# A change to a kernel

A Trainium2 kernel in raw Bass. Each change is traced through the code before it is run; then its result is given, and at the end why.

## The inputs

From the reference program:

~~~python
D_MODEL = 1024
BATCH = 1
SEQ = 128
DEPTH = 2
DEC_BATCH = 1
DEC_SEQ = 512
PAST_LEN = 128
GRID_W = 64
HEAD_DIM = 64
N_HEADS = D_MODEL // HEAD_DIM
H_RET = N_HEADS // 2
H_NA = N_HEADS - H_RET
RET_DK = HEAD_DIM
RET_DV = HEAD_DIM
RET_CHUNK = 128
WIN_R = 8
WIN_C = 16
NA_QB = 16
NA_KBW = NA_QB + WIN_C
NA_NCB = GRID_W // NA_QB
MLA_HEADS = N_HEADS
MLA_Q_LORA = 384
MLA_KV_LORA = 256
MLA_NOPE = 64
MLA_ROPE = 32
MLA_V = 64
MLA_SCALE = (MLA_NOPE + MLA_ROPE) ** -0.5
ROPE_BASE = 10000.0
D_FF = 4 * D_MODEL
Q_BLOCK = 128
N_A_LAYERS = (DEPTH + 1) // 2
N_C_LAYERS = DEPTH // 2
EPS = 1e-6
NEG_INF = -1e30
AC_IN = 2 * H_RET * RET_DK + 2 * H_RET * RET_DV + 3 * H_NA * HEAD_DIM
AC_OUT = H_RET * RET_DV + H_NA * HEAD_DIM
C_IN = MLA_Q_LORA + MLA_KV_LORA + MLA_ROPE
kernel_name = 'hybrid_retention_na_mla_flow_step'
~~~

The reference program's inputs, by name, type and shape:

~~~text
x_prompt: float32 [1, 128, 1024]
x_sample: float32 [1, 512, 1024]
state_ret_fwd: float32 [1, 1, 8, 64, 64]
state_ret_bwd: float32 [1, 1, 8, 64, 64]
cache_na_k: float32 [1, 1, 8, 128, 64]
cache_na_v: float32 [1, 1, 8, 128, 64]
cache_mla_ckv: float32 [1, 1, 128, 256]
cache_mla_kpe: float32 [1, 1, 128, 32]
c: float32 [1, 1024]
c_ctx: float32 [1024]
w_ada: float32 [2, 1024, 6144]
b_ada: float32 [2, 6144]
norm_gains: float32 [2, 4, 1024]
w_mlp_in: float32 [2, 1024, 4096]
w_mlp_out: float32 [2, 4096, 1024]
w_in_ac: float32 [1, 1024, 3584]
w_out_ac: float32 [1, 1024, 1024]
ret_decay_fwd: float32 [1, 8]
ret_decay_bwd: float32 [1, 8]
na_rpb: float32 [1, 8, 15, 31]
w_in_c: float32 [1, 1024, 672]
mla_q_norm: float32 [1, 384]
mla_kv_norm: float32 [1, 256]
w_uq: float32 [1, 384, 1536]
w_uk: float32 [1, 256, 1024]
w_uv: float32 [1, 256, 1024]
w_out_c: float32 [1, 1024, 1024]
~~~

## The kernel

This version passes the check below. Parts that the changes do not touch are left out, as marked.

~~~python
from contextlib import ExitStack
import concourse.bass as bass
from concourse import mybir
F32 = mybir.dt.float32
F32R = mybir.dt.float32r
ALU = mybir.AluOpType
ACT = mybir.ActivationFunctionType
AX = mybir.AxisListType
P = 128
D = 1024
KD = D // P
TL, TC = 512, 128
T = TL + TC
NP = 128
HALF = T // 2
ROWS, GRID_W = 8, 64
BLK = P // ROWS
NB = TL // P
HD = 64
NH = 8
NH_MLA = 16
KW = 32
NKEY = KW * ROWS
RPB_R, RPB_C = 15, 31
KQ, KKV = 3, 2
ROPE = 32
DFF = 4096
CH = 8
NCH = DFF // (CH * P)
# ... lines 30 to 33 left out
STAGE = 4
PIECE = 1024
SHIFT1, SCALE1, GATE1, SHIFT2, SCALE2, GATE2 = range(6)
A1, G1, A2, G2 = range(4)
ROW_GAIN, ROW_C, ROW_CTX, ROW_QN, ROW_KVN, VROWS = 0, 64, 72, 80, 83, 85
# ... lines 39 to 106 left out
    slots, before, after = [], [], []
    free, last = {}, -1
# ... lines 109 to 145 left out
UNIT_AT = first_of(UNITS)
# ... lines 147 to 156 left out
ADA = {}
MOD_NO = {"in0": 0, "in0m": 1, "in1": 2, "in1m": 3}
# ... lines 159 to 163 left out
ROUGH_AT = {0: (1, 2), 1: (1, 3), 2: (1, 4), 3: (1, 5), 4: (1, 6), 5: (1, 7), 8: (2, 0), 9: (2, 1)}
ROUGH_BANK = [7 if a % 2 and a >= 15 else 0 for a in range(4 * NH_MLA)]
SWAP = [c ^ 1 for c in range(ROPE)]
# ... lines 167 to 173 stand in the diff
OPS = 2 * KD
IN_C = (3, 4, 5, 0, 1, 2)
GROUPS = tuple((0, j) for j in range(4, 12)) + tuple((1, j) for j in range(12))
G_AC, G_MLP0, G_ALL = 6, 18, 20
ACC = 3
HALVES = (((0, HALF, 0),), ((HALF, TL, 0), (TL, T, 1)))
V_BANKS = (4, 3, 5, 6, 7)
# ... lines 181 to 186 left out
def ada_plan(layer):
    n, end = OPS * (G_AC if layer == 0 else G_MLP0), OPS * (G_MLP0 if layer == 0 else G_ALL)
    units = [(name, u) for name, c in mlp_stages(layer) for u in range(16 if c == NCH - 1 and name[0] == "d" else 8)]
    rate = {f"up{layer}0": 0, f"down{layer}0": 0, f"up{layer}0b": 0, f"down{layer}0b": 2}
    ops, steps = {}, {}
# ... lines 192 to 202 left out
def build(nc, i, o):
    top = ExitStack()
    with top:
        def sem(name):
            return top.enter_context(nc.semaphore(name))
        def sb(name, shape, dt=F32, stack=top):
            return stack.enter_context(nc.sbuf_tensor(name, shape, dt))
        def lay(offset, *rows):
            with ExitStack() as s:
                if offset:
                    sb(f"pad{len(pads)}", [P, offset * 256], stack=s)
                    pads.append(offset)
                return [sb(name, shape, dt, s) for name, shape, dt in rows]
        pads = []
        ps = top.enter_context(nc.psum_tensor("ps", [P, 8, 512], F32))
# ... lines 218 to 223 left out
        def pair(g, rows=slice(0, P)):
            b = first_bank(g)
            return ps[rows, b:b + 2, 0:HALF]
        def single(g, rows=slice(0, P)):
            return ps[rows, first_bank(g), 0:HALF]
        def half(s):
            return slice(HALF * s, HALF * (s + 1))
# ... lines 231 to 233 left out
        ident = sb("ident", [P, P])
        ones = sb("ones", [P, P])
        gnb = sb("gnb", [P, P])
        vecT = sb("vecT", [P, VROWS])
        badaT = sb("badaT", [P, 2, 48])
        mod = sb("mod", [P, 2, 48, 2])
        coef = sb("coef", [P, 2, 4, KD, 2])
        csil, cexp = sb("csil", [P, KD, 2]), sb("cexp", [P, 16])
        dec, lg, kpos, kdec = sb("dec", [P, 16]), sb("lg", [P, 8, 16]), sb("kpos", [P, 2]), sb("kdec", [P, 2, NH])
        rstd = sb("rstd", [P, T])
# ... lines 244 to 246 left out
        lgp, vmean, smean = sb("lgp", [P, 2, PAIRS]), sb("vmean", [P, 5, NH]), sb("smean", [P, NH])
        nt = sb("nt", [P, 2, T])
        stage = sb("stage", [P, STAGE, PIECE])
# ... lines 250 to 258 stand in the diff
        ada_rows = [rstd[:, 0:GRP]] * (G_AC // 2) + [nt[:, 0, 0:GRP]] * ((G_ALL - G_AC) // 2)
        oT, kn, nv, state, fin, kd, rvc, kT, gate, rv = lay(
            0, ("oT", [P, KD, T], F32), ("kn", [P, PAIRS, T + NP], F32), ("nv", [P, 5, 512], F32),
            ("state", [P, PAIRS, 2, HD], F32), ("fin", [P, NH, HD], F32), ("kd", [P, 2, 2, P], F32),
            ("rvc", [P, 512], F32), ("kT", [P, PAIRS, T], F32), ("gate", [P, PAIRS, T], F32), ("rv", [P, 5, 512], F32))
        [dmat] = lay(80, ("dmat", [P, 4, 1024], F32))
        hA_hi, hA_lo, dist = lay(94, ("hA_hi", [P, KD, T], F32R), ("hA_lo", [P, KD, T], F32R), ("dist", [P, 1024], F32))
        tpos, sd, sdc = lay(110, ("tpos", [P, 2, TL], F32), ("sd", [P, 2, 2, 512], F32), ("sdc", [P, 2, P], F32))
# ... lines 267 to 269 left out
        bias, mask, pA, pTA, kpast, vpast, nvs, smA, gnr = lay(
# ... lines 271 to 303 left out
        part_a = [nt[:, 1, 0:TL], rstd[:, 0:TL]]
        part_b = [sq[:, 0, 0:TL], sq[:, 1, 0:TL]]
        inv = nt[:, 0, 0:TL]
        [o8] = lay(40, ("o8", [P, KD, 2 * (T + NP)], F32R))
        xN, gy = lay(20, ("xN", [P, KD, T], F32), ("gy", [P, KD, HALF], F32))
# ... lines 309 to 315 stand in the diff
        ret_in, na_in, na_bias_in, mla_in = sem("ret_in"), sem("na_in"), sem("na_bias_in"), sem("mla_in")
        state_in = sem("state_in")
        rpb_in = sem("rpb_in")
# ... lines 319 to 321 left out
        filled, rows_t, rows_out, x_t, x_out = [sem(n) for n in ("filled", "rows_t", "rows_out", "x_t", "x_out")]
        c_exp, c_ready = sem("c_exp"), sem("c_ready")
        ada_done, modrow_done, mod_t, mod_out = [sem(n) for n in ("ada_done", "modrow_done", "mod_t", "mod_out")]
# ... lines 325 to 327 left out
        sq_done, added, sums_done, root_done, rs_ready, rstd_done = [
            [sem(f"{n}{s}") for s in range(2)]
            for n in ("sq_done", "added", "sums_done", "root_done", "rs_ready", "rstd_done")]
        x_done, h_full, h_hi_done, h_lo_done = [
            [sem(f"{n}{s}") for s in range(2)] for n in ("x_done", "h_full", "h_hi_done", "h_lo_done")]
# ... lines 333 to 358 left out
        class Chain:
            def __init__(self, engine, name):
                self.engine, self.sem, self.n, self.at = engine, sem(name), 0, 0
            def link(self, instruction):
                self.n += 1
                instruction.then_inc(self.sem, 1)
                self.engine.wait_ge(self.sem, self.at + self.n)
# ... lines 366 to 395 left out
                layer, c = int(name[4]), int(name[5])
                return mlp_out[layer][:, CH * c:CH * (c + 1), P * j:P * (j + 1)]
            return mats[name][:, :, P * j:P * (j + 1)]
# ... lines 399 to 408 stand in the diff
        def piece_width(n):
            for name, k in PIECES:
                if PIECE_AT[name] <= n < PIECE_AT[name] + k:
# ... lines 412 to 433 left out
        def act_split(act, n):
            if n >= PIECE_AT["end"]:
                return
            width = piece_width(n)
            act.wait_ge(w_in[n % STAGE], 16 * loads_until(n))
            if BEFORE[n] is not None:
                used, count = piece_done(BEFORE[n])
                act.wait_ge(used, count)
            nc.scalar.activation(hi_place(n)[:, 0:width], stage[:, n % STAGE, 0:width], ACT.Copy)\
                .then_inc(w_hi_done, 1)
        def dve_split(dve, n):
            if n >= PIECE_AT["end"]:
                return
            width = piece_width(n)
            dve.wait_ge(w_hi_done, n + 1)
            nc.vector.tensor_tensor(lo_place(n)[:, 0:width], stage[:, n % STAGE, 0:width],
                                    hi_place(n)[:, 0:width].bitcast(F32), ALU.subtract).then_inc(w_lo_done, 1)
# ... lines 451 to 463 left out
        def result_parts(k, s, y):
            first, w = 40 * s, 24 if s else 40
# ... lines 466 to 477 left out
        def _(sp):
            def load_piece(name, j):
                n = PIECE_AT[name] + j
                src = piece_source(name, j)
                if n >= STAGE:
                    sp.wait_ge(w_lo_done, n - STAGE + 1)
                dst = stage[:, n % STAGE, 0:piece_width(n)].rearrange("p (k m) -> p k m", k=src.shape[1])
                sp.dma_start(dst, src).then_inc(w_in[n % STAGE], 16)
            def load_queries(j):
                n = PIECE_AT["uq"] + j
                sp.wait_ge(w_lo_done, n - STAGE + 1)
                heads = mats["uq"].rearrange("p k (h c) -> p k h c", c=P)
                dst = stage[:, n % STAGE, 0:KQ * 2 * P].rearrange("p (k e m) -> p k e m", k=KQ, e=2)
                for e in range(2):
                    kind, at = UQ_UNITS[2 * j + e]
                    for k in range(KQ):
                        src = heads[:, k, 2 * at:2 * at + 2, 0:64] if kind == "n" else heads[:, k, 4 * at:4 * at + 4, 64:96]
                        to = dst[:, k, e, :].rearrange("p (h c) -> p h c", c=64 if kind == "n" else ROPE)
                        load = sp.dma_start(to, src)
                        load.then_inc(w_in[n % STAGE], 16)
            def turned_query(g):
                sp.wait_ge(q_turned, g + 1)
                for a in range(4):
                    rows = slice(ROPE * a, ROPE * (a + 1))
                    sp.dma_start(qm[64:96, 4 * g + a, :], turned_place(g)[rows]).then_inc(qrope_done, 16)
                    sp.dma_start(qm[96:P, 4 * g + a, :], plain_place(g)[rows]).then_inc(qrope_done, 16)
# ... lines 504 to 506 left out
            def load_slab(m):
# ... lines 508 to 511 left out
                src = i["w_ada"][layer].rearrange("(k p) m -> p k m", p=P)
                sp.dma_start(slab_place(m), src[:, k:k + SLAB_K, GRP * group:GRP * (group + 1)])\
                    .then_inc(slab_in[m % 2], 16)
            def load_mlp(layer):
                ops, _ = ADA[layer]
                for name, _ in mlp_stages(layer):
                    for j in range(dict(PIECES)[name]):
                        load_piece(name, j)
# ... lines 520 to 524 left out
                                load_slab(o // (2 * SLAB_K))
            def table_rows():
                rpb = i["na_rpb"][0]
# ... lines 528 to 533 stand in the diff
            sp.dma_start(vrow[0:64, :], i["norm_gains"].rearrange("l g (k p) -> (l g k) p", p=P)).then_inc(rows_in, 16)
            sp.dma_start(vrow[ROW_QN:ROW_QN + KQ, :], i["mla_q_norm"][0].rearrange("(k p) -> k p", p=P))\
                .then_inc(rows_in, 16)
# ... lines 537 to 557 stand in the diff
                    load_piece(name, j)
                    while n < SLABS * G_AC and n <= 1 + 5 * (PIECE_AT[name] + j - 5) // 8:
                        load_slab(n)
# ... lines 561 to 623 left out
            for a, b in ((0, 4), (4, 7), (7, 8)):
                sp.wait_ge(y_out, b)
                cols = slice(P * a, P * b)
                sp.dma_start(o["y_sample"][0, :, cols].rearrange("(b p) d -> p b d", p=P), ytok[:, 0:NB, cols])\
                    .then_inc(stored, 16)
                sp.dma_start(o["y_prompt"][0, :, cols], ytok[:, NB, cols]).then_inc(stored, 16)
            sp.wait_ge(stored, 16 * 12)
        @block.tensor
        def _(pe):
            mm = nc.tensor.matmul
            def free_pair(g):
                if g == UNIT_AT["uq"] + 2:
                    return
                back = 3 if UNIT_AT["uq"] + 3 <= g < UNIT_AT["out1"] else 2
# ... lines 638 to 643 left out
            def unit(name, u, k_tiles, m, x_hi, x_lo, ready=None, base=0, wide=None, beside=None, part=None):
# ... lines 645 to 649 left out
                hi, lo = [w[:, 0:k_tiles * wide].rearrange("p (k m) -> p k m", k=k_tiles)[:, :, base:base + m]
                          for w in (hi_place(n), lo_place(n))]
                for j, k in enumerate(range(k_tiles)):
# ... lines 653 to 656 left out
                    for s in halves:
                        out = ps[0:m, first_bank(g) + (s if only is None else 0), 0:HALF]
                        xh, xl = [(x[k] if isinstance(x, list) else x[:, k, :])[:, half(s)] for x in (x_hi, x_lo)]
# ... lines 660 to 664 left out
            def unit_pair(name, u, k_tiles, m, x_hi, x_lo, ready):
# ... lines 666 to 669 left out
                for k in range(k_tiles):
                    ready(k, k)
                    for e in range(2):
                        g, s = UNIT_AT[name] + u + e, unit_tile(name, u + e)[1]
                        hi, lo = [w[:, 0:k_tiles * m].rearrange("p (k m) -> p k m", k=k_tiles)[:, k]
                                  for w in (hi_place(n[e]), lo_place(n[e]))]
                        out = ps[0:m, first_bank(g), 0:HALF]
                        xh, xl = [(x[k] if isinstance(x, list) else x[:, k, :])[:, half(s)] for x in (x_hi, x_lo)]
                        mm(out, lo, xh, start=k == 0, stop=False)
                        mm(out, hi, xl, start=False, stop=False)
# ... lines 680 to 698 stand in the diff
                            last.then_inc(unit_done, 1)
            def sum_squares(name, s):
                at, n, out = NORM_AT[name], NORM_K[name], sums_at(name, s)
# ... lines 702 to 704 left out
                mm(out, ones[:], rstd[:, half(s)], start=True, stop=False)
# ... lines 706 to 709 left out
            def h_ready(name, s):
                return lambda k, j: pe.wait_ge(h_lo_done[s], KD * MOD_NO[name] + k + 1)
            def sum_rows(p, bank):
                pe.wait_ge(ada_acc, 2 * OPS * (p + 1))
                if p:
                    pe.wait_ge(mod_out, ADA_START + p)
# ... lines 716 to 719 left out
            def turn_rows(p, bank):
                pe.wait_ge(row_out, p + 1)
                for j in range(4):
                    last = nc.tensor.transpose(ps[:, bank, P * j:P * (j + 1)], ada_rows[p][:, P * j:P * (j + 1)], ident[:])
                last.then_inc(row_t, 1)
            pe.wait_ge(const_in, 16)
            pe.wait_ge(filled, 5)
# ... lines 727 to 750 stand in the diff
                    to = out[:, 0:ROWS * (cols.stop - cols.start)].rearrange("p (c r) -> p r c", r=ROWS)[:, 2 * b:2 * b + 2, :]
# ... lines 752 to 782 stand in the diff
                    turn_rows(turns_at_unit[j], 6)
                if j == 19:
                    pe.wait_ge(act_evac, EVAC[18][0])
                if j in sums_at_unit:
                    sum_rows(sums_at_unit[j], 1 if j == 19 else 6)
            pe.wait_ge(mod_out, ADA_START + 2)
            for part in range(2):
                for j in range(4):
                    n = PIECE_AT["rv"] + 4 * part + j
                    pe.wait_ge(w_lo_done, n + 1)
                    for b in range(5):
# ... lines 794 to 797 left out
                        for kk in range(2):
                            k = 2 * j + kk
                            xh, xl = [x[:, k, P * b:P * (b + 1)] for x in (hA_hi, hA_lo)]
# ... lines 801 to 810 left out
            def ret_scores(m, kt):
                if m or kt > 1:
                    pe.wait_ge(sd_done, NB * m + kt - 1)
                for e in range(2):
                    rows = slice(64 * e, 64 * e + 64)
# ... lines 816 to 818 left out
            def ret_context(m):
                if m:
                    pe.wait_ge(ret_out, m)
                for e in range(2):
                    rows = slice(64 * e, 64 * e + 64)
                    mm(ps[:, 6 + e, 0:P], kT[rows, m, TL:T], oT[rows, m, TL:T], start=True, stop=True)
                nc.tensor.transpose(ps[:, 6, P:2 * P], kT[:, m, TL:T], ident[:]).then_inc(ctx_done, 1)
# ... lines 826 to 832 left out
            def ret_end(m):
                pe.wait_ge(qe_done, m + 1)
                pe.wait_ge(state_done, 1)
                for s in range(2):
                    for e in range(2):
                        rows = slice(64 * e, 64 * e + 64)
# ... lines 839 to 860 left out
            pe.wait_ge(mod_out, ADA_START + G_AC // 2)
# ... lines 862 to 887 left out
            def na_scores(t):
# ... lines 889 to 891 left out
                for e in range(2):
                    rows, out = slice(64 * e, 64 * e + 64), ps[:, 2 * (t % 2) + e, :]
# ... lines 894 to 898 left out
                if b < NB:
                    for e in range(2):
                        rows, out = slice(64 * e, 64 * e + 64), ps[:, 2 * (t % 2) + e, :]
# ... lines 902 to 1225 left out
        def _(act):
            chain = Chain(act, "act_chain")
            f = nc.scalar.activation
            def square(name, s, k, src):
# ... lines 1230 to 1235 left out
                f(dst, src, ACT.Square).then_inc(sq_done[s], 1)
# ... lines 1237 to 1241 left out
            def operand(name, s, k):
                layer, which, shift = MODULATED[name]
                place, out = norm_place(name, s, k), hA_hi if name == "in0" else hM_hi
                act.wait_ge(h_full[s], KD * MOD_NO[name] + k + 1)
                if s == 0:
                    f(out[:, k, half(0)], place, ACT.Identity, bias=mod[:, layer, 8 * shift + k, 0:1])\
                        .then_inc(h_hi_done[0], 1)
                    return
                if name not in AFFINE_NO:
                    for a, b, g in HALVES[1]:
                        last = f(out[:, k, a:b], place[:, a - HALF:b - HALF], ACT.Identity,
                                 bias=mod[:, layer, 8 * shift + k, g:g + 1])
                    last.then_inc(h_hi_done[1], 1)
                    return
                for a, b, g in HALVES[1]:
                    part = place[:, a - HALF:b - HALF]
                    last = f(part, part, ACT.Identity, scale=coef[:, layer, which, k, g:g + 1],
                             bias=mod[:, layer, 8 * shift + k, g:g + 1])
                last.then_inc(affine_done, 1)
                act.wait_ge(affine_done, KD * AFFINE_NO[name] + k + 1)
                f(out[:, k, half(1)], place, ACT.Copy).then_inc(h_hi_done[1], 1)
# ... lines 1263 to 1277 left out
            def operands_beside(x_name, s, at, tiles):
                for k in tiles.get(at, ()):
                    operand(x_name, s, k)
            def split(name, u):
                for n in split_after(UNIT_AT[name] + u):
                    act_split(act, n)
            act.wait_ge(rows_out, 1)
            f(cexp[:], vecT[:, ROW_C:ROW_C + 16], ACT.Exp, scale=-1.0).then_inc(c_exp, 1)
            def token_squares(b):
                dst = (sq, nt)[b % 2][:].rearrange("p n t -> p (n t)")[:, 0:D]
                chain.link(f(dst, xtok[:, b, :], ACT.Square, accum_out=rs[:, 1, b:b + 1]))
# ... lines 1289 to 1314 stand in the diff
            for j in range(20):
                if j == 1 or j > 3:
                    act_split(act, 5 if j == 1 else j + 2)
# ... lines 1318 to 1343 left out
            def head_decays(h):
# ... lines 1345 to 1353 left out
                f(back_place(h), two(dist[:]), ACT.Exp, scale=back_lg[:, h:h + 1]).then_inc(d_exp, 1)
# ... lines 1355 to 1362 left out
            act.wait_ge(dist_in, 16)
# ... lines 1364 to 1411 left out
            def gn_root_step():
                act.wait_ge(gn_var, PAIRS)
                f(gnr[:, 0:5 * PAIRS, :].rearrange("p n h -> p (n h)"), ps[:, 6, 448:448 + 10 * PAIRS], ACT.Sqrt, bias=eps[:]).then_inc(gn_root, 1)
# ... lines 1415 to 1449 left out
            def up(name, u, v):
# ... lines 1451 to 1457 left out
                else:
                    f(r32[:, v % 2, cols], single(g), ACT.Relu).then_inc(act_evac, 1)
# ... lines 1460 to 1462 left out
                f(h2_hi[:, j, cols], r32[:, v % 2, cols], ACT.Square).then_inc(h2_hi_done, 1)
            def project_out(layer):
                name, y_name, x_name = f"out{layer}", f"y{layer}a", f"in{layer}m"
                for u in range(16):
# ... lines 1467 to 1472 left out
                    f(yT[:, j, half(s)], single(g), ACT.Copy).then_inc(act_evac, 1)
# ... lines 1474 to 1606 left out
            for m in range(8):
# ... lines 1608 to 1610 left out
                for s in range(2):
                    src = ps[64 * s:64 * s + 64, first_bank(g):first_bank(g) + 2, 0:384]
# ... lines 1613 to 1662 left out
            f(ident_r, ident[:], ACT.Copy).then_inc(pe_rows, 1)
# ... lines 1664 to 1701 left out
            for k in range(KD):
                act.wait_ge(y_t, k + 1)
                src = ps[:, 2 * (k % 2):2 * (k % 2) + 2, :].rearrange("p n c -> p (n c)")[:, 0:T]
                f(ytok[:, :, P * k:P * (k + 1)], src.rearrange("p (b f) -> p b f", b=5), ACT.Copy).then_inc(y_out, 1)
        @block.vector
        def _(dve):
            chain = Chain(dve, "dve_chain")
            link = chain.link
            tt, ts, stt = nc.vector.tensor_tensor, nc.vector.tensor_scalar, nc.vector.scalar_tensor_tensor
            def root(name, s):
                no = NORM_NO[name]
                dve.wait_ge(root_done[s], no + 1)
                nc.vector.reciprocal(spread(name, s), spread(name, s)).then_inc(rstd_done[s], 1)
            def residual(name, layer, which, r, s, k):
                first, cols = KD * r, half(s)
                dve.wait_ge(rstd_done[s], NORM_NO[name] + 1)
                if k >= 4:
                    dve.wait_ge(x_done[s], first + k - 3)
                place = norm_place(name, s, k)
                for a, b, g in HALVES[s]:
                    part = slice(a - HALF * s, b - HALF * s)
                    last = stt(place[:, part], yT[:, k, a:b], coef[:, layer, which, k, g:g + 1],
                               spread(name, s)[:, part], ALU.mult, ALU.mult)
                link(last)
                tt(xT[:, k, cols], xT[:, k, cols], place, ALU.add).then_inc(x_done[s], 1)
# ... lines 1727 to 1734 stand in the diff
                elif name not in AFFINE_NO:
                    for a, b, g in HALVES[1]:
                        part = slice(a - HALF, b - HALF)
                        last = stt(place[:, part], x[:, part], coef[:, layer, which, k, g:g + 1],
                                   spread(name, 1)[:, part], ALU.mult, ALU.mult)
                else:
                    last = tt(place, x, spread(name, 1), ALU.mult)
                last.then_inc(h_full[s], 1)
            def low(name, s, k):
                layer, _, shift = MODULATED[name]
                dve.wait_ge(h_hi_done[s], KD * MOD_NO[name] + k + 1)
                place, (hi, lo) = norm_place(name, s, k), (hA_hi, hA_lo) if name == "in0" else (hM_hi, hM_lo)
                hi, lo = hi[:, k, half(s)].bitcast(F32), lo[:, k, half(s)]
                if s == 0:
                    last = stt(lo, place, mod[:, layer, 8 * shift + k, 0:1], hi, ALU.add, ALU.subtract)
                elif name not in AFFINE_NO:
                    for a, b, g in HALVES[1]:
                        part = slice(a - HALF, b - HALF)
                        last = stt(lo[:, part], place[:, part], mod[:, layer, 8 * shift + k, g:g + 1], hi[:, part],
                                   ALU.add, ALU.subtract)
                else:
                    last = tt(lo, place, hi, ALU.subtract)
                last.then_inc(h_lo_done[s], 1)
            def last_tile(k):
                dve.wait_ge(rstd_done[0], NORM_NO["y1m"] + 1)
                link(stt(nt[:, k % 2, half(0)], yT[:, k, half(0)], coef[:, 1, G2, k, 0:1], spread("y1m", 0),
                         ALU.mult, ALU.mult))
                for out, y, x in result_parts(k, 0, nt[:, k % 2, half(0)]):
                    tt(out, y, x, ALU.add).then_inc(xN_first, 1)
            def coefficients(layer, part):
                which = {SCALE1: A1, GATE1: G1, SCALE2: A2, GATE2: G2}.get(part)
                if which is not None:
                    for g in range(2):
                        gain = vecT[:, ROW_GAIN + 32 * layer + 8 * which:ROW_GAIN + 32 * layer + 8 * which + 8]
                        m = mod[:, layer, 8 * part:8 * part + 8, g]
# ... lines 1770 to 1784 stand in the diff
                cols = ps[:, bank, :].rearrange("p (j c) -> p j c", j=4)
                for h in range(2):
                    at = slice(4 * (first + h), 4 * (first + h) + 4)
                    for g in range(2):
                        c = 32 * (2 * h + g)
                        last = tt(mod[:, layer, at, g], cols[:, :, c], badaT[:, layer, at], ALU.add)
                last.then_inc(mod_out, 1)
                dve.wait_ge(mod_out, ADA_START + p + 1)
# ... lines 1793 to 1810 left out
            nc.vector.tensor_copy(vecT[:], ps[:, 4, 0:VROWS]).then_inc(rows_out, 1)
            dve.wait_ge(rows_t, 2)
            nc.vector.tensor_copy(badaT[:].rearrange("p l f -> p (l f)"), ps[:, 5, 0:96]).then_inc(rows_out, 1)
            dve.wait_ge(c_exp, 1)
            link(ts(cexp[:], cexp[:], 1.0, None, ALU.add))
            link(nc.vector.reciprocal(cexp[:], cexp[:]))
            dve.wait_ge(csil_zero, 1)
            for g in range(2):
                tt(cwide[:, :, g], vecT[:, ROW_C + 8 * g:ROW_C + 8 * g + 8], cexp[:, 8 * g:8 * g + 8], ALU.mult)
            for g in range(2):
                last = tt(csil[:, :, g], vecT[:, ROW_C + 8 * g:ROW_C + 8 * g + 8], cexp[:, 8 * g:8 * g + 8], ALU.mult)
            last.then_inc(c_ready, 1)
# ... lines 1823 to 1829 stand in the diff
                else:
                    last = nc.vector.tensor_copy(xT[:, tiles, TL:T], src.rearrange("p (k t) -> p k t", k=4))
                last.then_inc(x_out, 1)
            def token_roots(s):
# ... lines 1834 to 1865 stand in the diff
                dve.wait_ge(decay_exp, 1)
                link(ts(w, y, -1.0, 1.0, ALU.mult, ALU.add))
                ts(w, w, 1e-30, None, ALU.max).then_inc(decay_arg, 1)
                ts(big, y, 0.5, None, ALU.is_gt)
                link(ts(y, y, 0.5, None, ALU.min))
                link(ts(z, y, -1.0, 2.0, ALU.mult, ALU.add))
                link(nc.vector.reciprocal(z, z))
                link(tt(z, z, y, ALU.mult))
# ... lines 1874 to 1879 left out
            def decay_end():
# ... lines 1881 to 1891 left out
                for e in range(2):
                    rows = slice(64 * e, 64 * e + 64)
# ... lines 1894 to 1920 left out
            def centred(dst, src, mean):
                src, dst = [x.rearrange("p (h d) -> p h d", d=HD) for x in (src, dst)]
# ... lines 1923 to 1925 left out
            def smaller_decay(h):
# ... lines 1927 to 1929 left out
                tt(diagonal, diagonal, ident[:, None, :].to_broadcast([P, 2, P]), ALU.add).then_inc(d_used, 1)
# ... lines 1931 to 1958 left out
            for b in range(5):
                src = ps[:, V_BANKS[b], :]
# ... lines 1961 to 1965 left out
                centred(rv[:, b, :], src, vmean[:, b, :]).then_inc(v_out, 1)
# ... lines 1967 to 1981 left out
            for m in range(PAIRS):
                decayed_scores(m, 0)
                decayed_scores(m, 1)
                if m == 0:
                    ts(dpos[:], dist[:], 0.0, None, ALU.max).then_inc(d_sides, 1)
                    dve.wait_ge(d_sides, 1)
                    ts(dist[:], dist[:], 0.0, None, ALU.min).then_inc(d_sides, 1)
# ... lines 1989 to 2000 left out
            def na_rowmin(t, e):
# ... lines 2002 to 2009 left out
                nc.vector.tensor_tensor_reduce(s32[2 * (t % 2) + e][:, 0:w], ps[:, 2 * (t % 2) + e, 0:w], add, -1.0,
                                               -LOWEST, ALU.add, ALU.min, smA[:, 0, x:x + 1]).then_inc(na_max, 1)
# ... lines 2012 to 2175 left out
            def key_latents(k):
# ... lines 2177 to 2185 left out
                ts(ckn[:, k, TL + NP:T + NP], nt[:, k, TL:T], gain, None, ALU.mult).then_inc(cn_full, 1)
            def key_positions():
# ... lines 2188 to 2190 left out
                tt(kmas[64:96, 0:TL], nt[0:ROPE, 0, 0:TL], nt[0:ROPE, 1, 0:TL], ALU.add).then_inc(km_rope, 1)
            def turned_queries(n, g):
# ... lines 2193 to 2202 left out
                tt(to, to, swapped, ALU.add).then_inc(q_turned, 1)
# ... lines 2204 to 2249 left out
            def late_sums(p, e, which):
                n = CTX + 10 * p + 6 + e
                if which == 0:
# ... lines 2253 to 2255 left out
                    tt(part_b[e], pT[:, n % P_RING, :], pT[:, (n + 2) % P_RING, :], ALU.add).then_inc(sum_b, 1)
# ... lines 2257 to 2259 left out
                tt(part_b[e], part_b[e], part_a[e], ALU.add).then_inc(sum_b, 1)
            def inverse(bank, c):
                cols = slice(P * c, P * (c + 1))
# ... lines 2263 to 2313 left out
            dve.wait_ge(rstd_done[1], NORM_NO["y1m"] + 1)
# ... lines 2315 to 2321 left out
        def _(pool):
            sub = nc.gpsimd.tensor_tensor
            nc.gpsimd.memset(cwide[:], 0.0).then_inc(csil_zero, 1)
# ... lines 2325 to 2330 left out
            def add_square(name, s, k):
# ... lines 2332 to 2336 left out
                sub(rstd[:, half(s)], rstd[:, half(s)], sq[:, k % 2, half(s)], ALU.add).then_inc(added[s], 1)
            def decay_product(h):
                pool.wait_ge(d_exp, h + 1)
                sub(two(dmat[:, h % 4, :]), two(dmat[:, h % 4, :]), back_place(h), ALU.mult).then_inc(d_prod, 1)
# ... lines 2341 to 2346 stand in the diff
            for h in range(4, 2 * PAIRS):
                decay_product(h)
            pool.wait_ge(dc_done, PAIRS)
# ... lines 2350 to 2353 left out
            def head_pair_low(k):
                pool.wait_ge(o_hi_done, k + 1)
                sub(h2_lo[:, k, :], oT[:, k, :], h2_hi[:, k, :].bitcast(F32), ALU.subtract).then_inc(o_lo_done, 1)
# ... lines 2357 to 2360 left out
            for n in range(3 * PAIRS):
# ... lines 2362 to 2364 left out
                for e in range(2):
                    u = (16, 8, 0)[i3]
                    sub(bm[:, n % 2, e, 0:NKEY].rearrange("p (c r) -> p c r", r=ROWS),
                        bias_window(2 * m + e, u),
                        mask[:, (0, 1, 3)[i3], :].rearrange("p (c r) -> p c r", r=ROWS), ALU.add).then_inc(bm_done, 1)
# ... lines 2370 to 2395 left out
            for k in range(KKV):
                pool.wait_ge(cn_hi, 2 * KQ + k + 1)
                sub(ck_lo[:, k, :], ckn[:, k, :], ck_hi[:, k, :].bitcast(F32), ALU.subtract).then_inc(cn_lo, 1)
# ... lines 2399 to 2410 left out
            def early_sums(p, e, which):
                n = CTX + 10 * p + e
                pool.wait_ge(m_e, n + 3 + 2 * which)
                if which == 0:
                    if p:
                        pool.wait_ge(sum_b, 4 * (p - 1) + 2 * e + 2)
                    sub(part_a[e], pT[:, n % P_RING, :], pT[:, (n + 2) % P_RING, :], ALU.add).then_inc(sum_a, 1)
                else:
                    pool.wait_ge(sum_a, 4 * p + e + 1)
                    sub(part_a[e], part_a[e], pT[:, (n + 4) % P_RING, :], ALU.add).then_inc(sum_a, 1)
            def pair_low(p):
                pool.wait_ge(o_hi_done, KD + p + 1)
                sub(o_lo[p], qm[:, 2 * p, :], o_hi[p].bitcast(F32), ALU.subtract).then_inc(o_lo_done, 1)
# ... lines 2424 to 2450 left out
def shape_constants():
    import numpy as np
    part = np.arange(P)
# ... lines 2454 to 2458 left out
    dist = d.astype(np.float32)
# ... lines 2460 to 2464 left out
    for b in range(NB):
        first = int(np.clip(b * BLK - 8, 0, GRID_W - KW))
# ... lines 2467 to 2501 left out
~~~

## The check

Each version is built for the chip and then run in the instruction-level simulator with its race detector on. The run must end, and the outputs must be finite and agree with the reference within bounds. A version can fail by a data race, a semaphore race, a deadlock, NaN or inf, wrong values, a read of memory that it has not written, or a refusal by the build. The simulator fills memory that was never written with NaN and refuses most reads of bytes that still belong to an earlier tile.

## Change 1, to the kernel above

~~~diff
--- before.py
+++ after.py
@@ -167,7 +167,8 @@
 NKB = len(KEY_ORDER)
 CTX = 4
 P_RING = 8
-ADA_START = 1
+ADA_START = 4
+ADA_Q = 256
 GRP = 512
 SLAB_K = 4
 SLABS = KD // SLAB_K
@@ -250,9 +251,9 @@
         w_hi = sb("w_hi", [P, 2, PIECE], F32R)
         w_lo = sb("w_lo", [P, 2, PIECE], F32R)
         xtok, vrow, brow = lay(0, ("xtok", [P, 5, D], F32), ("vrow", [VROWS, P], F32), ("brow", [96, P], F32))
-        [ada_a] = lay(64, ("ada_a", [P, KD, 4 * GRP], F32))
-        [modrow_a] = lay(130, ("modrow_a", [P, GRP], F32))
-        [cwide] = lay(62, ("cwide", [P, KD, 32], F32))
+        [ada_a] = lay(22, ("ada_a", [P, ADA_START, KD, 2 * ADA_Q], F32))
+        [modrow_a] = lay(88, ("modrow_a", [P, 2 * ADA_Q], F32))
+        [cwide] = lay(90, ("cwide", [P, KD, 32], F32))
         [slab_ac] = lay(32, ("slab_ac", [P, 2, SLAB_K, GRP], F32))
         [acc_ac] = lay(80, ("acc_ac", [P, ACC, 2, GRP], F32))
         slab_mlp, acc_mlp = lay(110, ("slab_mlp", [P, 2, SLAB_K, GRP], F32), ("acc_mlp", [P, ACC, 2, GRP], F32))
@@ -309,7 +310,8 @@
         [ytok] = lay(0, ("ytok", [P, 5, D], F32))
         const_in, rows_in, x_in = sem("const_in"), sem("rows_in"), sem("x_in")
         prompt_in = sem("prompt_in")
-        ada_in = [sem(f"ada_in{k}") for k in range(KD)]
+        ada_in = [sem(f"ada_in{q}") for q in range(ADA_START)]
+        spread_done = [sem(f"spread_done{s}") for s in range(2)]
         csil_zero = sem("csil_zero")
         decay_in, dist_in = sem("decay_in"), sem("dist_in")
         w_in = [sem(f"w_in{n}") for n in range(STAGE)]
@@ -399,10 +401,12 @@
         def sums_at(name, s):
             return spread(name, s)
         def spread(name, s):
+            if name == "in0":
+                return rstd[:, half(s)]
             bank = {"ckv": 7 - s, "in0m": 7, "in1m": 7, "in1": 7 - 3 * s}.get(name, 4 + s)
             return ps[:, bank, 0:HALF]
         def norm_place(name, s, k):
-            n = k % 4
+            n = k % 2 + 2 * s if name == "in0" else k % 4
             return nt[:, n // 2, HALF * (n % 2):HALF * (n % 2 + 1)]
         def blocks(s):
             return [slice(HALF * s + a, HALF * s + a + P) for a in (0, P, HALF - P)]
@@ -528,6 +532,8 @@
                 at = rpb[:, ROWS - 1:ROWS, 0:1]
                 src = bass.AP(at.tensor, at.offset, [[RPB_R * RPB_C, NH], [-RPB_C, ROWS], [1, ROWS * RPB_C]])
                 sp.dma_start(rpb_rows[:], src).then_inc(rpb_in, 16)
+            sp.dma_start(xtok[:, 0:NB, :], i["x_sample"][0].rearrange("(b p) d -> p b d", p=P)).then_inc(x_in, 16)
+            sp.dma_start(xtok[:, NB, :], i["x_prompt"][0]).then_inc(prompt_in, 16)
             sp.dma_start(ident[:], i["c_ident"]).then_inc(const_in, 16)
             sp.dma_start(vrow[ROW_C:ROW_C + 8, :], i["c"][0].rearrange("(k p) -> k p", p=P)).then_inc(rows_in, 16)
             sp.dma_start(vrow[ROW_CTX:ROW_CTX + 8, :], i["c_ctx"].rearrange("(k p) -> k p", p=P)).then_inc(rows_in, 16)
@@ -537,21 +543,27 @@
             sp.dma_start(vrow[ROW_KVN:VROWS, :], i["mla_kv_norm"][0].rearrange("(k p) -> k p", p=P))\
                 .then_inc(rows_in, 16)
             sp.dma_start(brow[:], i["b_ada"].rearrange("l (f p) -> (l f) p", p=P)).then_inc(rows_in, 16)
-            sp.dma_start(xtok[:, 0:NB, :], i["x_sample"][0].rearrange("(b p) d -> p b d", p=P)).then_inc(x_in, 16)
-            for k in range(KD):
-                sp.dma_start(ada_a[:, k, :], i["w_ada"][0, P * k:P * (k + 1), 0:4 * GRP]).then_inc(ada_in[k], 16)
-            for j in range(2):
-                load_piece("ac", j)
-            sp.dma_start(xtok[:, NB, :], i["x_prompt"][0]).then_inc(prompt_in, 16)
-            for j in range(2, STAGE):
-                load_piece("ac", j)
+            def load_ada(q):
+                columns = i["w_ada"][0][:, 0:2 * D].rearrange("(k p) (e m) -> p k e m", p=P, e=2)
+                for e in range(2):
+                    sp.dma_start(ada_a[:, q, :, ADA_Q * e:ADA_Q * (e + 1)], columns[:, :, e, ADA_Q * q:ADA_Q * (q + 1)])\
+                        .then_inc(ada_in[q], 16)
+            load_ada(0)
+            load_piece("ac", 0)
+            load_piece("ac", 1)
+            load_ada(1)
+            load_piece("ac", 2)
+            load_ada(2)
+            load_ada(3)
+            load_piece("ac", 3)
             sp.dma_start(kpos[:], i["c_kpos"]).then_inc(decay_in, 16)
             sp.dma_start(dec[:, 0:8], i["ret_decay_fwd"].to_broadcast([P, NH])).then_inc(decay_in, 16)
             sp.dma_start(dec[:, 8:16], i["ret_decay_bwd"].to_broadcast([P, NH])).then_inc(decay_in, 16)
+            table_rows()
+            sp.dma_start(dist[:], i["c_dist"]).then_inc(dist_in, 16)
+            sp.wait_ge(ada_done, ADA_START)
             load_slab(0)
             load_slab(1)
-            table_rows()
-            sp.dma_start(dist[:], i["c_dist"]).then_inc(dist_in, 16)
             n = 2
             for name, first in (("ac", STAGE), ("rv", 0), ("nv", 0)):
                 for j in range(first, dict(PIECES)[name]):
@@ -680,19 +692,15 @@
                         last = mm(out, hi, xh, start=False, stop=k == k_tiles - 1)
                         if k == k_tiles - 1:
                             last.then_inc(unit_done, 1)
-            def units_beside(units, part, beside=None):
+            def quarter_products(q, part, units):
                 pe.wait_ge(w_lo_done, units[-1] + 1)
-                together = KD - 2 if part else KD
-                steps = [(k, units) for k in range(together)]
-                steps += [(k, (g,)) for g in units for k in range(together, KD)]
-                for k, at_once in steps:
-                    if beside and k in beside:
-                        beside[k]()
+                for k in (2 * q, 2 * q + 1):
                     h_ready("in0", part)(k, k)
-                    for g in at_once:
+                    for g in units:
+                        first = k == 0 if g < 2 else k == 2
                         hi, lo = [w.rearrange("p (k m) -> p k m", k=KD)[:, k] for w in (hi_place(g), lo_place(g))]
                         out, xh, xl = ps[:, first_bank(g) + part, 0:HALF], hA_hi[:, k, half(part)], hA_lo[:, k, half(part)]
-                        mm(out, lo, xh, start=k == 0, stop=False)
+                        mm(out, lo, xh, start=first, stop=False)
                         mm(out, hi, xl, start=False, stop=False)
                         last = mm(out, hi, xh, start=False, stop=k == KD - 1)
                         if part and k == KD - 1:
@@ -727,24 +735,34 @@
             pe.wait_ge(rows_in, 16 * 6)
             nc.tensor.transpose(ps[:, 4, 0:VROWS], vrow[:], ident[0:VROWS, 0:VROWS]).then_inc(rows_t, 1)
             nc.tensor.transpose(ps[:, 5, 0:96], brow[:], ident[0:96, 0:96]).then_inc(rows_t, 1)
-            def ada_step(k):
-                pe.wait_ge(ada_in[k], 16)
-                for j in range(4):
-                    last = mm(ps[32 * j:32 * j + 32, 0, :], cwide[:, k, :], ada_a[:, k, GRP * j:GRP * (j + 1)],
-                              start=k == 0, stop=k == KD - 1)
-                if k == KD - 1:
-                    last.then_inc(ada_done, 1)
+            def ada_step(q):
+                pe.wait_ge(ada_in[q], 32)
+                rows, cols = 64 * (q % 2), slice(ADA_Q * (q // 2), ADA_Q * (q // 2 + 1))
+                for k in range(KD):
+                    for e in range(2):
+                        last = mm(ps[rows + 32 * e:rows + 32 * e + 32, 4, cols], cwide[:, k, :],
+                                  ada_a[:, q, k, ADA_Q * e:ADA_Q * (e + 1)], start=k == 0, stop=k == KD - 1)
+                last.then_inc(ada_done, 1)
+            def turn_modulation(q):
+                pe.wait_ge(modrow_done, q + 1)
+                if q:
+                    pe.wait_ge(mod_out, q)
+                rows, first = slice(64 * (q % 2), 64 * (q % 2) + 64), ADA_Q * (q // 2)
+                for n in range(2):
+                    last = nc.tensor.transpose(ps[:, 5, P * q + 64 * n:P * q + 64 * (n + 1)],
+                                               modrow_a[rows, first + P * n:first + P * (n + 1)], ident[rows, rows])
+                last.then_inc(mod_t, 1)
             def turn_tokens(j):
                 b, g = j // 2, j % 2
                 if j >= 4:
                     pe.wait_ge(x_out, j - 3)
                 for n in range(4):
-                    last = nc.tensor.transpose(ps[:, 4 + (j if j < 8 else j + 2) % 4, P * n:P * (n + 1)],
+                    last = nc.tensor.transpose(ps[:, 4 + j % 4, P * n:P * (n + 1)],
                                                xtok[:, b, P * (4 * g + n):P * (4 * g + n + 1)], ident[:])
                 last.then_inc(x_t, 1)
             def spread_rows(s):
                 pe.wait_ge(rs_ready[s], 1)
-                out = spread("in0", s)
+                out = ps[:, 6 + s, 0:HALF]
                 cols = (slice(0, 40), slice(40, 64))[s]
                 at = ident[:].rearrange("p (r c) -> p r c", r=2)[:, :, cols]
                 for b in range(NB):
@@ -752,31 +770,35 @@
                     last = mm(to, rs[:, 0, b:b + 1].to_broadcast([P, P]), at, start=True, stop=True)
                 if s:
                     last = mm(out[:, TL - HALF:], rs[:, 0, NB:NB + 1].to_broadcast([P, P]), ident[:], start=True, stop=True)
-                last.then_inc(rstd_done[s], 1)
+                last.then_inc(spread_done[s], 1)
             pe.wait_ge(x_in, 16)
             pe.wait_ge(rows_out, 2)
             for j in range(8):
                 turn_tokens(j)
-            pe.wait_ge(c_ready, 1)
-            for k in range(6):
-                ada_step(k)
-            pe.wait_ge(x_out, 8)
-            spread_rows(0)
-            ada_step(6)
-            ada_step(7)
-            pe.wait_ge(modrow_done, 1)
-            for n in range(4):
-                last = nc.tensor.transpose(ps[:, 1, P * n:P * (n + 1)], modrow_a[:, P * n:P * (n + 1)], ident[:])
-            last.then_inc(mod_t, 1)
             pe.wait_ge(prompt_in, 16)
             for j in range(8, 10):
                 turn_tokens(j)
-            pe.wait_ge(mod_out, ADA_START)
             sums_at_unit, turns_at_unit = {8: 0, 14: 1, 19: 2}, {9: 0, 15: 1}
-            units_beside((0, 1), 0, {6: lambda: spread_rows(1)})
+            pe.wait_ge(c_ready, 1)
             pe.wait_ge(x_out, 10)
-            units_beside((2,), 0)
-            units_beside((0, 1, 2), 1)
+            ada_step(0)
+            spread_rows(0)
+            spread_rows(1)
+            turn_modulation(0)
+            for q in range(ADA_START):
+                units = (0, 1, 2) if q else (0, 1)
+                quarter_products(q, 0, units)
+                if q == 1:
+                    pe.wait_ge(rstd_done[0], 1)
+                    pe.wait_ge(rstd_done[1], 1)
+                    quarter_products(0, 0, (2,))
+                if q < ADA_START - 1:
+                    ada_step(q + 1)
+                quarter_products(q, 1, units)
+                if q == 1:
+                    quarter_products(0, 1, (2,))
+                if q < ADA_START - 1:
+                    turn_modulation(q + 1)
             for j in range(3, 20):
                 unit("ac", j, KD, P, hA_hi, hA_lo)
                 if j in turns_at_unit:
@@ -1289,26 +1311,34 @@
             def token_roots(s):
                 cols = (slice(0, NB), slice(NB, NB + 1))[s]
                 f(rs[:, 0, cols], rs[:, 1, cols], ACT.Sqrt, scale=1.0 / D, bias=eps[:]).then_inc(root_done[s], 1)
+            def spread_copy(s):
+                act.wait_ge(spread_done[s], 1)
+                f(rstd[:, half(s)], ps[:, 6 + s, 0:HALF], ACT.Copy).then_inc(rstd_done[s], 1)
+            def modulation_row(q):
+                act.wait_ge(ada_done, q + 1)
+                rows, cols = slice(64 * (q % 2), 64 * (q % 2) + 64), slice(ADA_Q * (q // 2), ADA_Q * (q // 2 + 1))
+                f(modrow_a[rows, cols], ps[rows, 4, cols], ACT.Copy).then_inc(modrow_done, 1)
             act.wait_ge(x_in, 16)
             for b in range(NB):
                 token_squares(b)
+            act.wait_ge(prompt_in, 16)
+            token_squares(NB)
             token_roots(0)
-            act.wait_ge(ada_done, 1)
-            f(modrow_a[:], ps[:, 0, :], ACT.Copy).then_inc(modrow_done, 1)
-            act_split(act, 0)
-            act_split(act, 1)
-            for k in range(KD):
-                operand("in0", 0, k)
-                if k == 1:
-                    act.wait_ge(prompt_in, 16)
-                    token_squares(NB)
-                    token_roots(1)
-            act.wait_ge(x_t, 10)
-            act_split(act, 2)
-            for k in range(KD):
-                operand("in0", 1, k)
-                if k == 3:
-                    act_split(act, 3)
+            token_roots(1)
+            modulation_row(0)
+            spread_copy(0)
+            spread_copy(1)
+            for q in range(ADA_START):
+                if q in (0, 1):
+                    act_split(act, 2 * q)
+                for s in range(2):
+                    operand("in0", s, 2 * q)
+                    operand("in0", s, 2 * q + 1)
+                    if s == 0 and q == 0:
+                        act_split(act, 1)
+                    if s == 0 and q < ADA_START - 1:
+                        modulation_row(q + 1)
+            act_split(act, 3)
             def row_copy(p, bank):
                 act.wait_ge(ada_red, p + 1)
                 f(ada_rows[p], ps[:, bank, :], ACT.Copy).then_inc(row_out, 1)
@@ -1727,8 +1757,9 @@
             def modulate(name, s, k):
                 layer, which, _ = MODULATED[name]
                 dve.wait_ge(rstd_done[s], NORM_NO[name] + 1)
-                if k >= 4:
-                    dve.wait_ge(h_lo_done[s], KD * MOD_NO[name] + k - 3)
+                back = 2 if name == "in0" else 4
+                if k >= back:
+                    dve.wait_ge(h_lo_done[s], KD * MOD_NO[name] + k - back + 1)
                 place, x = norm_place(name, s, k), xT[:, k, half(s)]
                 if s == 0:
                     last = stt(place, x, coef[:, layer, which, k, 0:1], spread(name, 0), ALU.mult, ALU.mult)
@@ -1770,15 +1801,20 @@
                         last = stt(coef[:, layer, which, :, g], m, 1.0 if which in (A1, A2) else 0.0, gain,
                                    ALU.add, ALU.mult)
                     link(last)
-            def first_columns():
-                dve.wait_ge(mod_t, 1)
-                cols = ps[:, 1, :].rearrange("p (n j c) -> p j n c", n=4, j=4)
+            def first_columns(q):
+                dve.wait_ge(mod_t, q + 1)
+                cols = ps[:, 5, P * q:P * (q + 1)].rearrange("p (n e c) -> p e n c", n=2, e=2)
                 for g in range(2):
-                    last = tt(mod[:, 0, 0:16, g].rearrange("p (j n) -> p j n", j=4), cols[:, :, :, g],
-                              badaT[:, 0, 0:16].rearrange("p (j n) -> p j n", j=4), ALU.add)
+                    to, bias = [x.rearrange("p (e q n) -> p e q n", e=2, q=ADA_START)[:, :, q, :]
+                                for x in (mod[:, 0, 0:16, g], badaT[:, 0, 0:16])]
+                    last = tt(to, cols[:, :, :, g], bias, ALU.add)
                 last.then_inc(mod_out, 1)
-                dve.wait_ge(mod_out, 1)
-                coefficients(0, SCALE1)
+                dve.wait_ge(mod_out, q + 1)
+                for g in range(2):
+                    gain = vecT[:, ROW_GAIN + 8 * A1 + 2 * q:ROW_GAIN + 8 * A1 + 2 * q + 2]
+                    m = mod[:, 0, 8 * SCALE1 + 2 * q:8 * SCALE1 + 2 * q + 2, g]
+                    last = stt(coef[:, 0, A1, 2 * q:2 * q + 2, g], m, 1.0, gain, ALU.add, ALU.mult)
+                link(last)
             def mod_pair(p, bank):
                 layer, first = GROUPS[2 * p]
                 dve.wait_ge(row_t, p + 1)
@@ -1823,7 +1859,7 @@
             def turned_out(j):
                 b, g = j // 2, j % 2
                 dve.wait_ge(x_t, j + 1)
-                src, tiles = ps[:, 4 + (j if j < 8 else j + 2) % 4, :], slice(4 * g, 4 * g + 4)
+                src, tiles = ps[:, 4 + j % 4, :], slice(4 * g, 4 * g + 4)
                 if b < NB:
                     dst = xT[:, tiles, 0:TL].rearrange("p k (c r) -> p k r c", r=ROWS)[:, :, 2 * b:2 * b + 2, :]
                     last = nc.vector.tensor_copy(dst, src.rearrange("p (k r c) -> p k r c", k=4, r=2))
@@ -1834,32 +1870,26 @@
                 cols = (slice(0, NB), slice(NB, NB + 1))[s]
                 dve.wait_ge(root_done[s], 1)
                 nc.vector.reciprocal(rs[:, 0, cols], rs[:, 0, cols]).then_inc(rs_ready[s], 1)
-            for j in range(8):
+            for j in range(10):
                 turned_out(j)
             token_roots(0)
-            first_columns()
-            modulate("in0", 0, 0)
-            modulate("in0", 0, 1)
-            dve_split(dve, 0)
-            low("in0", 0, 0)
-            dve_split(dve, 1)
-            for k in range(2, KD):
+            token_roots(1)
+            for q in range(ADA_START):
+                first_columns(q)
+                k = 2 * q
                 modulate("in0", 0, k)
-                low("in0", 0, k - 1)
-                if k == 4:
-                    turned_out(8)
-                    turned_out(9)
-                    token_roots(1)
-            low("in0", 0, KD - 1)
-            dve_split(dve, 2)
-            dve.wait_ge(h_lo_done[0], KD)
-            for k in range(KD):
+                modulate("in0", 0, k + 1)
+                if q == 0:
+                    dve_split(dve, 0)
+                low("in0", 0, k)
+                low("in0", 0, k + 1)
                 modulate("in0", 1, k)
-                if k:
-                    low("in0", 1, k - 1)
-                if k == 5:
-                    dve_split(dve, 3)
-            low("in0", 1, KD - 1)
+                modulate("in0", 1, k + 1)
+                if q == 0:
+                    dve_split(dve, 1)
+                if q == 1:
+                    dve_split(dve, 2)
+            dve_split(dve, 3)
             y, w, ln, z, z2, s, big, out = [lg[:, n, :] for n in range(8)]
             back = lg[:, 0, 0:8]
             def decay_start():
@@ -2341,6 +2371,12 @@
                 pool.wait_ge(d_prod, h - 2)
                 diagonal = two(dmat[:, h % 4, :])[:, :, 384:512]
                 sub(diagonal, diagonal, ident[:, None, :].to_broadcast([P, 2, P]), ALU.add).then_inc(d_used, 1)
+            def first_low(k):
+                pool.wait_ge(h_hi_done[1], k + 1)
+                sub(hA_lo[:, k, half(1)], norm_place("in0", 1, k), hA_hi[:, k, half(1)].bitcast(F32), ALU.subtract)\
+                    .then_inc(h_lo_done[1], 1)
+            for k in range(KD):
+                first_low(k)
             decay_product(3)
             pool.wait_ge(v_done, 8)
             nc.gpsimd.memset(bias[:], 0.0).then_inc(bias_zero, 1)
~~~

### Trace

1. The hunks, in order:
- Constants: ADA_START 1→4, ADA_Q=256.
- Layout: ada_a, modrow_a and cwide move.
- Semaphores: ada_in becomes 4, and two spread_done are added.
- `spread("in0")` becomes rstd; `norm_place` of in0 has two slots per half.
- SP: tokens load first, four `load_ada`, slabs after `ada_done`.
- PE: `units_beside` becomes `quarter_products`; ada uses bank 4, its transposes bank 5, spread banks 6/7.
- ACT: spread_copy, modulation_row, quarter loop.
- DVE: `back`=2, `first_columns(q)`, tokens in banks 4+j%4, quarter loop.
- Pool: `first_low(k)`.

2. Space. An offset unit is 256 fp32, 1 KiB. xtok is 0..20, with vrow and brow to 21. ada_a is 4·8·512·4 B = 64 KiB, 22..86. modrow_a is 88..90 and cwide 90..91. hA_hi starts at 94, so it no longer shares bytes with ada_a. slab_ac (32..48) and acc_ac (80..92) now do. `sp.wait_ge(ada_done, ADA_START)` stands before `load_slab(0)`, so no slab lands under a live ada_a. Of the outputs in 0..80, oT, kT and gate come from units that finish after ada_step(3). The code that writes acc_ac is left out. A product needs a slab, hence ada_done 4. acc slot 2 starts at 88, where modrow_a lies; if DVE issues the products, they follow first_columns(3), which waits `mod_t` 4.

3. DMA. Each quarter loads two [P,8,256] blocks, 16 each, on ada_in[q]; PE waits 32, the full total. The view `(e m)` with e=2 gives shift and scale; quarter q holds column tiles 2q and 2q+1. All four quarters and pieces 0..3 are issued before the SP wait, so PE can reach ada_step(3).

4. ada_step. q=0 writes bank 4 partitions 0..63, columns 0..255; q=1 partitions 64..127; q=2 partitions 0..63, columns 256..511; q=3 partitions 64..127 of those columns. e=0 and e=1 are different quadrants. Per the Trainium skill (PSUM), a first matmul clears the whole bank's bits for its quadrants, not data. Does q=2's start damage q=0? That group is closed, and turn_modulation(0) already waited for its copy. Does ACT read bank 4 while PE writes? turn_modulation(q) waits modrow_done q+1 and precedes ada_step(q+1), so the two never meet.

5. Transposes. Input is [64,128], identity `ident[rows, rows]` on the same partitions, output [128,64] at P*q+64n in bank 5. Columns decode as (n, e, c) with c=32, and c=g is the nonzero row of cwide. The target `(e q n)` gives 8e+2q+n, matching SHIFT1=0 and SCALE1=1. PE waits `mod_out` q before transposing q≥1, so DVE has left bank 5. The inline coef slice 2q..2q+1 uses gain rows of A1=0, and `link(last)` follows both writes.

6. Tokens. j=8 and 9 go to banks 4 and 5, after x_out 5 and 6, which free j=4 and 5. `pe.wait_ge(x_out, 10)` precedes ada_step(0) and both spreads, so banks 4..7 are free. ACT's Square writes nt for b=1 and 3; chain waits close them before spread_copy raises rstd_done, which every modulate awaits.

7. Spread. rs_ready comes from DVE token_roots, fed by ACT token_roots issued before modulation_row(0), so ACT does not block its own producer. spread_copy fills rstd[0:320] and [320:640]. The next visible writer of rstd, `row_copy`, comes after PE's sum_rows at unit 8.

8. Does unit 2 overwrite the spread? first_bank is left out; the old wait on x_out 10 before unit 2 suggests banks 6/7. quarter_products(1,0,(0,1,2)) writes unit 2 before `pe.wait_ge(rstd_done[0], 1)`. It first waits h_lo_done[0]≥3, which DVE raises only after its own rstd_done[0] wait. Part 1's h_lo_done[1]≥3 descends from rstd_done[1] likewise. The printed waits come late but the order exists.

9. Accumulation of unit 2: k=2 has start, then k=3; then quarter 0 for unit 2 adds k=0,1 with start false. Part 1 does the same. Later k=4..7 add, and k=7 stops. Units 0 and 1 start at k=0. unit_done rises three times, in the order 0,1,2, at part 1, k=7.

10. Can the first quarter deadlock? ACT: split 0, operands (0,0),(0,1), split 1, modulation_row(1). DVE: modulates 0,1; split 0; lows; modulates of half 1; split 1. PE then has w_lo_done 2 and h_lo_done[0] 2, runs products and ada_step(1), and frees ACT for half 1. Pool raises h_lo_done[1] to 2. Then turn_modulation(1). No cycle.

11. Quarter 1: PE wants w_lo_done 3. DVE's split 2 follows modulate(1,2) and (1,3), which need h_lo_done[1] 1 and 2, already coming from Pool. ACT has split 2 first. ACT then waits ada_done 3; PE reaches ada_step(2) without needing later ACT work. Quarter 3: no ada_step and no modulation_row(4); split 3 is last on both engines, before PE unit 3.

12. Slots. Half 0 uses nt[:,0], half 1 nt[:,1], by k%2. modulate k waits h_lo_done[s]≥k-1, so k=2 waits low 0 and k=7 waits low 5. For half 1 the low is Pool's, after h_hi_done[1] k+1, so ACT's reads of the slot are over too. The removed `dve.wait_ge(h_lo_done[0], KD)` guarded slots once shared, now separate.

13. `first_low` subtracts without the shift. That is right only if in0 is in AFFINE_NO, where ACT's in-place Identity puts scale and bias into the slot. AFFINE_NO's definition is left out. The operands are three SBUF tensors, with no PSUM, so Pool may read them.

14. The removed `act.wait_ge(x_t, 10)` guarded act_split(2), perhaps because hi_place(2) lies over xtok. ACT now passes ada_done 1 earlier, and PE raises it after all ten transposes. Matmuls complete in order per the Trainium skill (TensorE), so xtok is free. The printed lines do not show whether hi_place(2) or rpb_rows lies in 22..62.

15. mod bytes: DVE writes tiles from 2q+2 upward while ACT may read shift tiles 2q and 2q+1; even the span of the write lies above. Later waits use ADA_START+p, so the counts shift together.

16. Nothing printed fails. The riskiest access is unit 2 in a bank that held the spread, closed by `dve.wait_ge(rstd_done[s], NORM_NO[name] + 1)` ahead of the h_lo_done that PE awaits. What stays open is AFFINE_NO and the unseen places of piece 2 and rpb_rows. The forecast is that the version passes.

Verdict before the run: it passes the check (chance of passing: 77 in 100).

### Result

The version passed the check. It also gave the right result on a Trainium2 chip.

## Why change 1 passed

A near version failed with a data race:

~~~text
RaceCondition: Single-core race (core 0)
WRITE(ada_a) without proper synchronization with prior op WRITE(cwide) which is Pool instruction #5, but this WRITE is only synchronized with Pool instructions through #4. The current op is SDMA packets on HWDGE queue of SP (qSPDynamicHW) engines 0,1,2,3,4,5,6,7,8,9,10,11,12,13,14,15 (#16 on engine 0).
Prior Instruction I-18661 :  PL Memset out=[dt.float32@cwide_set:[[256, 128], [1, 256]]] mode=Const constant=0  update:S[csil_zero]++1
[cut]
~~~

From that version to this one:

~~~diff
--- before.py
+++ after.py
@@ -254,5 +254,5 @@
         [ada_a] = lay(22, ("ada_a", [P, ADA_START, KD, 2 * ADA_Q], F32))
         [modrow_a] = lay(88, ("modrow_a", [P, 2 * ADA_Q], F32))
-        [cwide] = lay(62, ("cwide", [P, KD, 32], F32))
+        [cwide] = lay(90, ("cwide", [P, KD, 32], F32))
         [slab_ac] = lay(32, ("slab_ac", [P, 2, SLAB_K, GRP], F32))
         [acc_ac] = lay(80, ("acc_ac", [P, ACC, 2, GRP], F32))
@@ -1330,6 +1330,6 @@
             spread_copy(1)
             for q in range(ADA_START):
-                if q == 0:
-                    act_split(act, 0)
+                if q in (0, 1):
+                    act_split(act, 2 * q)
                 for s in range(2):
                     operand("in0", s, 2 * q)
@@ -1339,6 +1339,5 @@
                     if s == 0 and q < ADA_START - 1:
                         modulation_row(q + 1)
-                if q < 2:
-                    act_split(act, 2 + q)
+            act_split(act, 3)
             def row_copy(p, bank):
                 act.wait_ge(ada_red, p + 1)
@@ -1889,6 +1888,7 @@
                 if q == 0:
                     dve_split(dve, 1)
-                if q in (1, 2):
-                    dve_split(dve, 1 + q)
+                if q == 1:
+                    dve_split(dve, 2)
+            dve_split(dve, 3)
             y, w, ln, z, z2, s, big, out = [lg[:, n, :] for n in range(8)]
             back = lg[:, 0, 0:8]
~~~

The easiest place to break was `cwide` against the moved `ada_a`. `ada_a` holds 4·8·512·4 = 65,536 bytes, so `lay(22, ...)` spans 22..86 KiB. In the near version, `cwide` at 62..63 KiB lay inside quarter 2 (54..70 KiB).

Pool's `nc.gpsimd.memset(cwide[:], 0.0)` raises `csil_zero`. Printed DVE code waits on that, but SP issues `load_ada(q)` with no printed wait on it. The message names exactly this pair: WRITE(ada_a) by a DMA on SP's queue against the `cwide` Memset, Pool instruction #5, with synchronization only through #4. The same DMA could also replace `cwide` while the ada products still needed it.

`[cwide] = lay(90, ...)` puts its 1 KiB at 90..91, above `ada_a` and above `modrow_a` (88..90), and below `hA_hi` at 94. In the kernel before the change the two were also disjoint: `cwide` at 62..63, `ada_a` at 64..128.

The rule comes from the message: overlapping writes by Pool and a DMA need an ordering. Here separate bytes remove the need. The moved splits are not named in the message; their effect alone was not run.

The trace in hindsight. Step 2 decided it in part: it gave `ada_a` 22..86 and `cwide` 90..91, which are disjoint. It never set the Pool memset against the unguarded SP loads, and step 16 called unit 2's bank the riskiest access instead. One detail of step 2 is wrong: it says that `acc_ac` (80..92) now shares bytes with `ada_a`, as if that were new, but the old `ada_a` at 64..128 already covered it; only the overlap with `slab_ac` is new. Step 2 named only `modrow_a` under acc slot 2 (88..92), though `cwide` lies there too; its last reads are in `ada_step(3)`, before `ada_done` reaches 4, and the slabs follow that.

Steps 2, 8, 13 and 14 rested on left-out lines: the writer of `acc_ac`, `first_bank`, `AFFINE_NO`, and the places of `hi_place(2)` and `rpb_rows`. The pass in the simulator, with the right result on the chip, leaves no sign of a fault in any of them.

To carry over. When a DMA destination grows or moves in a hand-laid overlay, compute its byte range and compare it with every small buffer another engine initialises early, such as by a Pool memset, unless the issuing queue waits for that buffer's writes and its last reads.
